# A change to a kernel

A Trainium2 kernel in Tile. Each change is traced through the code before it is run; then its result is given, and at the end why.

## The inputs

From the reference program:

~~~python
D_MODEL = 1024
BATCH = 1
SEQ = 256
DEPTH = 2
HEAD_DIM = 64
ATTN_Q_HEADS = 8
ATTN_KV_HEADS = 2
ATTN_GROUP = ATTN_Q_HEADS // ATTN_KV_HEADS
ATTN_WIDTH = ATTN_Q_HEADS * HEAD_DIM
ATTN_KV_WIDTH = ATTN_KV_HEADS * HEAD_DIM
WINDOW = 128
ATTN_BLOCK = 128
RWKV_HEADS = 8
RWKV_WIDTH = RWKV_HEADS * HEAD_DIM
DECAY_LORA = 64
ICLR_LORA = 64
GATE_LORA = 128
RWKV_SIZES = (RWKV_WIDTH, RWKV_WIDTH, RWKV_WIDTH, DECAY_LORA, ICLR_LORA, GATE_LORA)
RWKV_COLS = sum(RWKV_SIZES)
RWKV_LN_EPS = 64e-5
RET_HEADS = 8
RET_WIDTH = RET_HEADS * HEAD_DIM
RET_CHUNK = 128
ROPE_BASE = 10000.0
N_BRANCH = 3
IN_SIZES = (ATTN_WIDTH, ATTN_KV_WIDTH, ATTN_KV_WIDTH, RWKV_COLS,
            RET_WIDTH, RET_WIDTH, RET_WIDTH, RET_WIDTH, N_BRANCH * D_MODEL)
IN_WIDTH = sum(IN_SIZES)
D_FF = -((-8 * D_MODEL) // (3 * 256)) * 256
NORM_EPS = 1e-6
kernel_name = 'hybrid_swa_rwkv7_retention_block'
_drawn_inputs = setup_inputs
def setup_inputs(seed: int = 0) -> dict:
    key = jax.random.key(seed)
    ks = jax.random.split(key, 25)
    L = DEPTH
    def nrm(k, shape, scale):
        return jax.random.normal(k, shape, jnp.float32) * scale
    return {
        'x': nrm(ks[0], (BATCH, SEQ, D_MODEL), 1.0),
        'norm1_g': 1.0 + nrm(ks[1], (L, D_MODEL), 0.02),
        'w_in': nrm(ks[2], (L, D_MODEL, IN_WIDTH), D_MODEL ** -0.5),
        'attn_q_norm_g': 1.0 + nrm(ks[3], (L, HEAD_DIM), 0.02),
        'attn_k_norm_g': 1.0 + nrm(ks[4], (L, HEAD_DIM), 0.02),
        'attn_sinks': nrm(ks[5], (L, ATTN_Q_HEADS), 0.5),
        'w_attn_o': nrm(ks[6], (L, ATTN_WIDTH, D_MODEL), ATTN_WIDTH ** -0.5),
        'rwkv_shift_mu': jax.random.uniform(ks[7], (L, RWKV_COLS), jnp.float32),
        'rwkv_w0': jax.random.uniform(ks[8], (L, RWKV_WIDTH), jnp.float32, minval=-6.0, maxval=1.0),
        'rwkv_w2': nrm(ks[9], (L, DECAY_LORA, RWKV_WIDTH), 0.1 * DECAY_LORA ** -0.5),
        'rwkv_a0': nrm(ks[10], (L, RWKV_WIDTH), 0.1),
        'rwkv_a2': nrm(ks[11], (L, ICLR_LORA, RWKV_WIDTH), ICLR_LORA ** -0.5),
        'rwkv_g2': nrm(ks[12], (L, GATE_LORA, RWKV_WIDTH), GATE_LORA ** -0.5),
        'rwkv_k_k': 0.85 + nrm(ks[13], (L, RWKV_WIDTH), 0.02),
        'rwkv_k_a': 1.0 + nrm(ks[14], (L, RWKV_WIDTH), 0.02),
        'rwkv_r_k': nrm(ks[15], (L, RWKV_HEADS, HEAD_DIM), 0.1),
        'rwkv_lnx_g': 1.0 + nrm(ks[16], (L, RWKV_WIDTH), 0.02),
        'rwkv_lnx_b': nrm(ks[17], (L, RWKV_WIDTH), 0.02),
        'w_rwkv_o': nrm(ks[18], (L, RWKV_WIDTH, D_MODEL), RWKV_WIDTH ** -0.5),
        'w_ret_o': nrm(ks[19], (L, RET_WIDTH, D_MODEL), RET_WIDTH ** -0.5),
        'w_out': nrm(ks[20], (L, D_MODEL, D_MODEL), D_MODEL ** -0.5),
        'norm2_g': 1.0 + nrm(ks[21], (L, D_MODEL), 0.02),
        'w_ffn_gate': nrm(ks[22], (L, D_MODEL, D_FF), D_MODEL ** -0.5),
        'w_ffn_up': nrm(ks[23], (L, D_MODEL, D_FF), D_MODEL ** -0.5),
        'w_ffn_down': nrm(ks[24], (L, D_FF, D_MODEL), D_FF ** -0.5),
    }
def setup_inputs(seed=0):
    import zlib
    import numpy as np
    out = dict(_drawn_inputs(seed))
    spreads = {}
    factors = {'attn_q_norm_g': 8.0,
     'attn_k_norm_g': 8.0,
     'attn_sinks': 4.004,
     'rwkv_w2': 8.0,
     'rwkv_a0': 3.261,
     'rwkv_k_k': 8.0,
     'rwkv_k_a': 5.838,
     'rwkv_lnx_g': 6.147,
     'rwkv_lnx_b': 6.112}
    for name, (base, spread) in spreads.items():
        noise = np.random.default_rng([zlib.crc32(name.encode()), seed]).standard_normal(out[name].shape)
        drawn = base * np.exp(spread * noise) if base else spread * noise
        out[name] = jnp.asarray(drawn.astype(out[name].dtype))
    for name, factor in factors.items():
        out[name] = (out[name] * factor).astype(out[name].dtype)
    return out
~~~

## The kernel

This version passes the check below. Parts that the changes do not touch are left out, as marked.

~~~python
import heapq
import math
from contextlib import ExitStack, contextmanager
import numpy as np
import concourse.bass as bass
import concourse.tile as tile
from concourse import mybir
from concourse._compat import with_exitstack
F32 = mybir.dt.float32
F32R = mybir.dt.float32r
AF = mybir.ActivationFunctionType
ALU = mybir.AluOpType
AX = mybir.AxisListType
PSUM = bass.MemoryType.PSUM
L = 2
T = 256
D = 1024
H = 8
DFF = 2816
DECAY_C = -0.5 * float(np.exp(-0.5))
NEG = -1e30
NRAW, NWH, NWL, NR, NM, NS, NK = 3, 3, 3, 14, 5, 4, 5
AHEAD = 1
LAT_SAME, LAT_X, LAT_IN, LAT_SIDE, LAT_OUT, LAT_DMA, LAT_ISSUE = 130, 150, 250, 400, 200, 930, 1290
TAU, UCOLD, UWARM, UMIN = 2000, 0.45, 0.75, 0.6
_CONST = {}
# ... lines 27 to 29 left out
    cols = {}
# ... lines 31 to 69 left out
_INS = ["x", "norm1_g", "w_in", "attn_q_norm_g", "attn_k_norm_g", "attn_sinks", "w_attn_o",
# ... lines 71 to 74 left out
    def __init__(self, prog, name, eng):
        self._p, self._n, self._e = prog, name, eng
    def __getattr__(self, method):
        fn = getattr(self._e, method)
        def call(*args, **kw):
            self._p.add(self._n, method, fn, args, kw)
        return call
def _is_ap(a):
    return hasattr(a, "tensor") and hasattr(a, "ap")
class _Pool:
    def __init__(self, name, bufs, pool):
        self.name, self.bufs, self.pool = name, bufs, pool
class Program:
    def __init__(self, nc):
        self.nc, self.ops, self.acc, self.tiles, self.tags, self.bulk = nc, [], {}, {}, {}, False
        self.stream, self.split, self.urgent, self.unit, self.after = 0, False, False, 0, None
        self.bundle = None
    def engine(self, name, eng):
        return _Engine(self, name, eng)
    def tile(self, pool, *a, **k):
        bufs = k.get("bufs", pool.bufs)
        ap = pool.pool.tile(*a, **k)
        key = (pool.name, k.get("tag") or k["name"])
        q = self.stream if self.stream == 1 or pool.name in ("s", "sm", "pss") else 0
        self.tags.setdefault(key, [bufs, {}])[1].setdefault(q, []).append(ap.tensor.name)
        self.tiles[ap.tensor.name] = (key, q)
        return ap
    @contextmanager
    def together(self, share=1.0):
        self.bundle = [None, share]
        yield
        self.bundle = None
    def latest(self, stream):
        return max((i for i, o in enumerate(self.ops) if o["stream"] == stream and not o["bulk"] and o["eng"] == "DVE"), default=None)
    @staticmethod
    def region(ap):
        t = ap.tensor
        row = 1
        for n in t.shape[1:]:
            row *= n
        p0, f0 = divmod(ap.offset, row)
        ext = 0
        for st, n in list(ap.ap)[1:]:
            ext += abs(st) * (n - 1)
        return p0, p0 + list(ap.ap)[0][1], f0, f0 + ext + 1
    def cost(self, eng, method, args, kw, out, ins):
        n = 1
        for _, c in list(out.ap)[1:]:
# ... lines 123 to 130 left out
        src = any(_psum(a) for a in ins)
# ... lines 132 to 154 left out
    def dense(eng, method, args, kw):
        if eng != "PE":
            return 0.0
        a = args[1] if method == "transpose" else kw["lhsT"]
        return a.ap[0][1] / 128.0
# ... lines 160 to 168 left out
        def edge(j, kind):
            if j != i:
                preds[j] = max(preds.get(j, 0), kind)
# ... lines 172 to 203 left out
        self.ops.append(dict(eng=eng, calls=[(fn, args, kw)], preds=preds, touch=set(touched),
                             cost=cost, method=method, bulk=self.bulk and eng == "PE",
                             stream=self.stream, split=self.split, unit=self.unit, dense=self.dense(eng, method, args, kw),
                             urgent=self.urgent or (eng != "PE" and any(self.tiles[t][0][0] == "psg" for t in touched))))
    @staticmethod
    def lat(a, b, bulk=False):
        if a == b:
            return 0 if a in ("PE", "DMA") else LAT_SAME
        if b == "DMA":
            return LAT_ISSUE
        if a == "DMA":
            return LAT_DMA
        if a == "PE":
            return LAT_OUT
        if b == "PE":
            return LAT_IN if bulk else LAT_SIDE
        return LAT_X
# ... lines 221 to 257 left out
        def key(i):
            o = ops[i]
            if o["bulk"]:
                return (3 if util < UMIN else 1, bl[i])
            if o["urgent"]:
                return (4, bl[i])
            if o["split"]:
                if o["eng"] == "DMA":
                    return (3, -o["unit"])
                return (3 if o["unit"] <= cur + AHEAD else 1, -o["unit"])
            return (2, bl[i])
        def push(i):
            heapq.heappush(wait[ops[i]["eng"]], (est[i], i))
# ... lines 271 to 363 left out
    def emit(self, tc):
        order = self.order = self.schedule()
        with tc.manual_schedule():
            for i in order:
                for fn, args, kw in self.ops[i]["calls"]:
                    fn(*args, **kw)
def _psum(a):
    return a.space == PSUM
@with_exitstack
def hybrid_kernel(ctx: ExitStack, tc: tile.TileContext, A: dict, cst_d: bass.AP, out: bass.AP, layers=L):
    nc = tc.nc
    rec = Program(nc)
    TL = rec.tile
    V, S, P, G = rec.engine("DVE", nc.vector), rec.engine("ACT", nc.scalar), rec.engine("PE", nc.tensor), rec.engine("POOL", nc.gpsimd)
    dma = rec.engine("DMA", nc.sync).dma_start
    _, off = _constants()
    NC = cst_d.shape[1]
    pool = lambda name, bufs, **k: _Pool(name, bufs, ctx.enter_context(tc.tile_pool(name=name, bufs=bufs, **k)))
    cp = pool("const", 1)
# ... lines 383 to 397 left out
    RT = lambda shape, name: TL(r_p, shape, F32, tag="r", name=name)
    MT = lambda shape, name: TL(m_p, shape, F32, tag="m", name=name)
    ST = lambda shape, name: TL(s_p, shape, F32, tag="s", name=name)
    KT = lambda shape, name: TL(k_p, shape, F32, tag="k", name=name)
    PG = lambda shape, name: TL(ps_g, shape, F32, tag="g", name=name)
    PS = lambda shape, name: TL(ps_s, shape, F32, tag="s", name=name)
    def bc(ap, shape):
        return ap.to_broadcast(shape)
    def tt(out, a, b, op):
        V.tensor_tensor(out=out, in0=a, in1=b, op=op)
    def stt(out, a, sc, b, op0, op1):
        V.scalar_tensor_tensor(out=out, in0=a, scalar=sc, in1=b, op0=op0, op1=op1)
    def ts(out, a, s1, s2, op0, op1=None):
        if op1 is None:
            V.tensor_scalar(out=out, in0=a, scalar1=s1, scalar2=None, op0=op0)
        else:
            V.tensor_scalar(out=out, in0=a, scalar1=s1, scalar2=s2, op0=op0, op1=op1)
    def act(out, a, f, scale=1.0, bias=0.0, **k):
        S.activation(out=out, in_=a, func=f, scale=scale, bias=bias, **k)
    def mm(out, lhsT, rhs, start=True, stop=True):
        P.matmul(out, lhsT=lhsT, rhs=rhs, start=start, stop=stop)
    HR = (slice(0, 64), slice(64, 128))
    MUL, ADD, SUB, MAX = ALU.mult, ALU.add, ALU.subtract, ALU.max
    x_t = [TL(cp, [128, D], F32, name=f"x{i}") for i in range(2)]
    cst = TL(cp, [128, NC], F32, name="cst")
    def C(name):
        o, n = off[name]
        return cst[:, o:o + n]
    def load_g(src, l):
        g = MT([128, D], "gbc")
        for cb in range(2):
            rec.after = rec.latest(0)
            dma(out=g[:, cb * 512:(cb + 1) * 512], in_=bcast_rows(src, 512, l * D + cb * 512))
        rec.after = None
        return g
    def bcast_rows(src, n, o):
        return bass.AP(tensor=src.tensor, offset=src.offset + o, ap=[[0, 128], [1, n]])
    gbc = MT([128, D], "gbc")
    ni = off["ident"][1]
    for cb in range(2):
        rec.urgent, rec.split, rec.unit = cb == 0, cb == 1, 1.5
        c_ = slice(cb * 512, (cb + 1) * 512)
        dma(out=x_t[0][:, c_], in_=A["x"][0, 0:128, c_])
        dma(out=gbc[:, c_], in_=bcast_rows(A["norm1_g"], 512, cb * 512))
        if cb == 0:
            dma(out=cst[:, :ni], in_=cst_d[:, :ni])
        dma(out=x_t[1][:, c_], in_=A["x"][0, 128:256, c_])
    rec.split = False
    ident = C("ident")
    wcount = [-1]
    def wunit(src, nk, n):
        wcount[0] += 1
        s_, rec.split, rec.stream, rec.unit = rec.stream, True, 0, wcount[0]
        raw = TL(raw_p, [128, nk, n], F32, tag="raw", name="raw", bufs=NRAW)
        dma(out=raw, in_=src.rearrange("(k p) n -> p k n", p=128))
        wh = TL(wh_p, [128, nk, n], F32R, tag="wh", name="wh", bufs=NWH)
        S.copy(wh, raw)
        wl = TL(wl_p, [128, nk, n], F32R, tag="wl", name="wl", bufs=NWL)
        tt(wl, raw, wh.bitcast(F32), SUB)
        rec.split, rec.stream = False, s_
        return wh, wl
    def mm3(ps, xh, xl, wh, wl, first, last):
        mm(ps, xh, wh, first, False)
        mm(ps, xh, wl, False, False)
        mm(ps, xl, wh, False, last)
    def gemm_tok(w, lhs, nkt, n, ps, kt0=0, tot=None, tts=(0, 1)):
        tot = nkt if tot is None else tot
        nk = 1024 // n
        for u in range(0, nkt, nk):
            c = min(nk, nkt - u)
            wh, wl = wunit(w[u * 128:(u + c) * 128, :], c, n)
            for t in tts:
                for k in range(c):
                    kt = kt0 + u + k
                    xh, xl = lhs(kt, t)
                    rec.bulk = True
                    mm3(ps[t][:, :n], xh, xl, wh[:, k, :], wl[:, k, :], kt == 0, kt == tot - 1)
                    rec.bulk = False
    def lhs_of(tiles):
        def f(kt, t):
            h, lo = tiles[kt // 4]
            return (h[:, kt % 4, t * 128:(t + 1) * 128], lo[:, kt % 4, t * 128:(t + 1) * 128])
        return f
    def transposes(dst, src, n=4):
        for j in range(n):
            P.transpose(dst[:, j * 128:(j + 1) * 128], src[:, j * 128:(j + 1) * 128], ident)
    def split(pt, hi, lo):
        S.copy(hi, pt)
        tt(lo, pt, hi.bitcast(F32), SUB)
    def new_norm():
        st = {"ss": TL(sm_p, [128, 4], F32, tag="nss", name="nss"), "tiles": []}
        return st
    def norm_cb(st, cb):
        hi = TL(ht_p, [128, 4, T], F32R, tag="ht", name="hth")
        lo = TL(ht_p, [128, 4, T], F32R, tag="ht", name="htl")
        st["tiles"].append((hi, lo))
    def norm_part(st, g, t, cb):
        hi, lo = st["tiles"][cb]
        xs = x_t[t][:, cb * 512:(cb + 1) * 512]
        xg = ST([128, 512], "xg")
        tt(xg, xs, g[:, cb * 512:(cb + 1) * 512], MUL)
        pt = PS([128, 512], "ptn")
        transposes(pt, xg)
        split(pt.rearrange("p (k t) -> p k t", k=4),
              hi[:, :, t * 128:(t + 1) * 128], lo[:, :, t * 128:(t + 1) * 128])
        jk = ST([128, 512], "jk")
        act(jk, xs, AF.Square, accum_out=st["ss"][:, 2 * t + cb:2 * t + cb + 1])
    def norm_stats(st):
        sq = TL(sm_p, [128, 2], F32, tag="nsq", name="nsq")
        ss3 = st["ss"].rearrange("p (t c) -> p t c", t=2)
        tt(sq.rearrange("p (t o) -> p t o", o=1), ss3[:, :, 0:1], ss3[:, :, 1:2], ADD)
        ts(sq, sq, 1.0 / D, 1e-6, MUL, ADD)
        rs = TL(sm_p, [128, 2], F32, tag="nrs", name="nrs")
        G.tensor_tensor(out=rs, in0=sq, in1=C("mh")[:, :2], op=ALU.pow)
        hrs = TL(sm_p, [128, 2], F32, tag="nhrs", name="nhrs")
        ts(hrs, rs, 0.5, None, MUL)
        st["rs"], st["hrs"] = rs, hrs
    st = new_norm()
    for cb in range(2):
        norm_cb(st, cb)
        for i in range(2):
            norm_part(st, gbc, i, cb)
    dma(out=cst[:, ni:], in_=cst_d[:, ni:])
    norm_stats(st)
    vraw = ST([68, 128], "vraw")
    dma(out=vraw[0:28, :], in_=A["rwkv_shift_mu"].rearrange("l (c p) -> (l c) p", p=128))
    vo = {}
    for i, (nm, key) in enumerate([("w0", "rwkv_w0"), ("a0", "rwkv_a0"), ("kk", "rwkv_k_k"),
                                   ("ka", "rwkv_k_a"), ("rk", "rwkv_r_k")]):
        src = A[key]
        if nm == "rk":
            src = src.rearrange("l h n -> l (h n)")
        dma(out=vraw[28 + 8 * i:36 + 8 * i, :], in_=src.rearrange("l (c p) -> (l c) p", p=128))
        vo[nm] = 28 + 8 * i
    vec = TL(cp, [128, 68], F32, name="vec")
    pv = PS([128, 68], "pv")
    P.transpose(pv, vraw, ident[0:68, 0:68])
    S.copy(vec, pv)
    omu = TL(cp, [128, 28], F32, name="omu")
    ts(omu, vec[:, 0:28], -1.0, 1.0, MUL, ADD)
    hw = TL(cp, [128, 16], F32, name="hw")
    ts(hw, vec[:, 28:44], 0.5, None, MUL)
    nka = TL(cp, [128, 8], F32, name="nka")
    ts(nka, vec[:, vo["ka"]:vo["ka"] + 8], -1.0, None, MUL)
    oka = TL(cp, [128, 8], F32, name="oka")
    ts(oka, vec[:, vo["ka"]:vo["ka"] + 8], -1.0, 1.0, MUL, ADD)
    qng = TL(cp, [128, 2, 2, 64], F32, name="qng")
    snk = TL(cp, [128, 16], F32, name="snk")
    for l in range(L):
        dma(out=qng[:, l, 0, :], in_=bcast_rows(A["attn_q_norm_g"], 64, l * 64))
        dma(out=qng[:, l, 1, :], in_=bcast_rows(A["attn_k_norm_g"], 64, l * 64))
    dma(out=snk, in_=bcast_rows(A["attn_sinks"], 16, 0))
# ... lines 550 to 555 left out
    for l in range(layers):
        w_in = A["w_in"][l]
        hts = st["tiles"]
# ... lines 559 to 562 left out
        dma(out=wa2[0:64, :], in_=A["rwkv_w2"][l])
        dma(out=wa2[64:128, :], in_=A["rwkv_a2"][l])
        dma(out=g2, in_=A["rwkv_g2"][l])
        def proj_tok(c0, n, name):
            ps = [PG([128, n], name) for _ in range(2)]
            gemm_tok(w_in[:, c0:c0 + n], hT, 8, n, ps)
            return ps
# ... lines 570 to 582 left out
        def rope_T(ps, dstT, keep=None):
            for t in range(2):
                t1, t2 = rope(ps, t)
                if keep is not None and t == 0:
                    qr = keep
                else:
                    qr = ST([128, 512], "qr")
                tt(qr, t1, t2, ADD)
                pt = PS([128, 512], "ptr")
                transposes(pt, qr)
                S.copy(dstT[:, :, t * 128:(t + 1) * 128], pt.rearrange("p (k t) -> p k t", k=4))
        rec.stream = 2
# ... lines 595 to 597 left out
        rec.stream = 0
# ... lines 599 to 603 left out
        RB = TL(z_p, [128, T], F32, tag="RB", name="RB", bufs=1)
# ... lines 605 to 614 left out
        for u in (6, 2, 3, 0, 1, 4, 5):
# ... lines 616 to 637 left out
            if u == 6:
# ... lines 639 to 660 left out
                EI = TL(r_p, [128, 4, 4, 65], F32, tag="r", name="EI")
# ... lines 662 to 664 left out
                EN = RT([128, 4, T], "EN")
                act(EN, cum, AF.Exp, scale=-DECAY_C)
                PC = TL(sm_p, [128, 4, 4], F32, tag="PC", name="PC")
                S.copy(PC, EI[:, :, :, 64])
            rec.stream = 0
        ob = []
        def head_sums(src, name):
            ph = PS([128, 2, 4, 2], name)
            for p in range(4):
                for t in range(2):
                    mm(ph[:, t, p, :], src[:, p, t * 128:(t + 1) * 128], C("hsel"))
            return ph
        def rwkv_rest():
# ... lines 678 to 694 left out
            for i in range(2):
                pb = PS([128, 2, T], "pb")
                for j in range(2):
                    p = 2 * i + j
                    mm(pb[:, j, :], sel[:, 2 * p:2 * p + 2, :].rearrange("p a b -> p (a b)"), rin_b)
                for j in range(2):
                    p = 2 * i + j
                    stt(kkn[:, p, :], zk[:, p, :], vcol("kk", p), pb[:, j, :], MUL, MUL)
            k2 = RT([128, 4, T], "k2")
            for p in range(4):
                ts(k2[:, p, :], na[:, p, :], nka[:, l * 4 + p:l * 4 + p + 1], oka[:, l * 4 + p:l * 4 + p + 1], MUL, ADD)
            tt(k2, k2, zk, MUL)
            tt(na, na, kkn, MUL)
            X, BK = [None] * 4, []
            c4 = lambda ap: ap.rearrange("p (c t) -> p c t", c=4)
            for p in range(4):
                if p % 2 == 0:
                    BK.append(RT([128, 2, 4, 2, 64], "BK"))
                X[p] = RT([128, 2, 4, 128], "X")
                bk = BK[p // 2][:, p % 2]
                for par in range(2):
                    r_ = HR[par]
                    tt(bk[r_, :, par, :], c4(na[r_, p, :]), c4(EN[r_, p, :]), MUL)
                    tt(bk[r_, :, 1 - par, :], c4(k2[r_, p, :]), c4(EN[r_, p, :]), MUL)
                    tt(X[p][r_, par, :, 0:64], c4(kkn[r_, p, :]), EI[r_, p, :, 0:64], MUL)
                    tt(X[p][r_, par, :, 64:128], c4(zr[r_, p, :]), EI[r_, p, :, 1:65], MUL)
            GA = RT([128, 4, 4, 64], "GA")
            GR = RT([128, 4, 4, 64], "GR")
            BKT = [RT([128, 2, 4, 128], "BKT") for _ in range(2)]
            for p in range(4):
                bk = BK[p // 2][:, p % 2]
                pgs = [PS([128, 4, 128], "pg") for _ in range(2)]
                with rec.together(0.5):
                    for c in range(4):
                        for par in range(2):
                            r_ = HR[par]
                            mm(pgs[par][:, c, :], bk[r_, c].rearrange("p a b -> p (a b)"), X[p][r_, par, c, :])
                for par in range(2):
                    pg = pgs[par]
                    r_, q_ = HR[par], HR[1 - par]
                    gm = C("gmask")
                    tt(GA[r_, p], pg[r_, :, 0:64], bc(gm[r_, 0:64].unsqueeze(1), [64, 4, 64]), MUL)
                    tt(GR[r_, p], pg[r_, :, 64:128], bc(gm[r_, 64:128].unsqueeze(1), [64, 4, 64]), MUL)
                    tt(X[p][q_, par], pg[q_], bc(gm[q_].unsqueeze(1), [64, 4, 128]), MUL)
                pt = PS([128, 4, 128], "ptb")
                for c in range(4):
                    P.transpose(pt[:, c, :], bk[:, c].rearrange("p a b -> p (a b)"), ident)
                S.copy(BKT[p // 2][:, p % 2], pt)
            Y = RT([128, 32, 32], "Y")
            blk = lambda ap: ap.rearrange("p a c (h t) -> p t h (a c)", h=2)
            V.transpose(Y.rearrange("p t (h q) -> p t h q", h=2), blk(GA))
            Tt = RT([128, 32, 32], "Tt")
            G.memset(Tt, 0.0)
            V.tensor_copy(Tt.rearrange("p j i -> p (j i)")[:, 0:1024:33], bc(C("dlane"), [128, 32]))
            prod = RT([128, 31, 31], "prod")
            for m in range(31):
                n_, w_ = 31 - m, m + 1
                tt(prod[:, 0:n_, 0:w_], bc(Y[:, w_:32, m:m + 1], [128, n_, w_]), bc(Tt[:, m:m + 1, 0:w_], [128, n_, w_]), MUL)
                tt(Tt[:, w_:32, 0:w_], Tt[:, w_:32, 0:w_], prod[:, 0:n_, 0:w_], ADD)
            M = RT([128, 4, 4, 64], "M")
# ... lines 755 to 777 left out
            SV = [RT([128, 2, 4, 2, 64], "SV") for _ in range(2)]
            for t in range(2):
# ... lines 780 to 784 left out
                for c in range(2):
                    r_ = HR[c]
                    for par in range(2):
                        S.copy(SV[t][HR[1 - par], c, :, par, :], pv4[r_, :, par, :])
            for par in range(2):
                G.memset(SV[0][HR[par], 0, :, par, :], 0.0)
            rk = RT([128, 4, T], "rk")
            for p in range(4):
                stt(rk[:, p, :], zr[:, p, :], vcol("rk", p), k2[:, p, :], MUL, MUL)
            pbs = head_sums(rk, "pbs")
            bsum = TL(sm_p, [128, 2, 8], F32, tag="bsum", name="bsum")
            S.copy(bsum.rearrange("p t (a b) -> p t a b", b=2), pbs)
            yT = RT([128, 4, T], "yT")
            ysb = [RT([128, 8, 64], "ysb") for _ in range(2)]
            Sn = None
            for c in range(4):
                t, ci = c // 2, c % 2
                sv = SV[t][:, ci]
                pr = PS([128, 4, 64], "pr")
                for p in range(4):
                    for par in range(2):
                        mm(pr[HR[par], p, :], X[p][:, par, c, 0:64], sv[:, p, par, :])
                RS = ST([128, 4, 64], "RS")
                S.copy(RS, pr)
                py = PS([128, 4, 64], "py")
                with rec.together(0.6):
                    for p in range(4):
                        for par in range(2):
                            mm(py[HR[par], p, :], sv[:, p, par, :], X[p][:, par, c, 64:128], p == 0, False)
                pu = PS([128, 4, 64], "pu")
                for p in range(4):
                    for par in range(2):
                        mm(pu[HR[par], p, :], M[HR[par], p, c, :], RS[HR[par], p, :])
                S.copy(sv[HR[0], :, 0, :], pu[HR[0]])
                S.copy(sv[HR[1], :, 1, :], pu[HR[1]])
                if c < 3:
                    pd = PS([128, 4, 64], "pd")
                    for p in range(4):
                        for par in range(2):
                            mm(pd[HR[par], p, :], BKT[p // 2][:, p % 2, c, 64 * par:64 * par + 64], sv[:, p, par, :])
                    svn = SV[(c + 1) // 2][:, (c + 1) % 2]
                    if c == 0:
                        base = pd
                    else:
                        base = ST([128, 4, 64], "Sb")
                        tt(base, pd, Sn, ADD)
                    for par in range(2):
                        r_ = HR[par]
                        tt(svn[r_, :, par, :], base[r_], bc(PC[r_, :, c:c + 1], [64, 4, 64]), MUL)
                    if c < 2:
                        Sn = TL(sm_p, [128, 4, 64], F32, tag="Sn", name="Sn")
                        tt(Sn, base, bc(PC[:, :, c:c + 1], [128, 4, 64]), MUL)
                with rec.together(0.6):
                    for p in range(4):
                        for par in range(2):
                            mm(py[HR[par], p, :], sv[HR[par], p, par, :], GR[HR[par], p, c, :], False, p == 3)
                S.copy(yT[:, :, c * 64:(c + 1) * 64], py)
            lnx = MT([128, 2, 512], "lnx")
            rec.after = rec.latest(1)
            dma(out=lnx[:, 0, :], in_=bcast_rows(A["rwkv_lnx_g"], 512, l * 512))
            dma(out=lnx[:, 1, :], in_=bcast_rows(A["rwkv_lnx_b"], 512, l * 512))
            rec.after = None
            ob.extend([None, None])
            obh = TL(r_p, [128, 4, T], F32R, tag="r", name="obh")
            obl = TL(r_p, [128, 4, T], F32R, tag="r", name="obl")
            ob[:] = [obh, obl]
            for t in range(2):
                y = ysb[t]
                yf = y.rearrange("p h v -> p (h v)")
                pyt = PS([128, 512], "pyt")
                for p in range(4):
                    P.transpose(pyt[:, p * 128:(p + 1) * 128], yT[:, p, t * 128:(t + 1) * 128], ident)
                py3 = pyt.rearrange("p (h v) -> p h v", h=8)
                mu = TL(sm_p, [128, 8, 1], F32, tag="gmu", name="gmu")
                V.tensor_reduce(out=mu[:, :, 0], in_=py3, axis=AX.X, op=ADD)
                ts(mu, mu, -1.0 / 64, None, MUL)
                tt(y, py3, bc(mu, [128, 8, 64]), ADD)
                sq = ST([128, 8, 64], "gsq")
                act(sq, y, AF.Square)
                vr = TL(sm_p, [128, 8, 1], F32, tag="gvr", name="gvr")
                V.tensor_reduce(out=vr[:, :, 0], in_=sq, axis=AX.X, op=ADD)
                ts(vr, vr, 1.0 / 64, 64e-5, MUL, ADD)
                gr = TL(sm_p, [128, 8, 1], F32, tag="ggr", name="ggr")
                G.tensor_tensor(out=gr[:, :, 0], in0=vr[:, :, 0], in1=C("mh")[:, :8], op=ALU.pow)
                bv = ST([128, 8, 64], "bv")
                tt(bv, vt[:, t, :].rearrange("p (h v) -> p h v", h=8), bc(bsum[:, t, :].unsqueeze(2), [128, 8, 64]), MUL)
                bvf = bv.rearrange("p h v -> p (h v)")
                tt(bvf, bvf, lnx[:, 1, :], ADD)
# ... lines 873 to 879 left out
                transposes(pt, yf)
                split(pt.rearrange("p (k t) -> p k t", k=4), obh[:, :, t * 128:(t + 1) * 128], obl[:, :, t * 128:(t + 1) * 128])
        rec.stream = 1
        rwkv_rest()
        rec.stream = 0
        rec.stream = 3
        psq = proj_tok(0, 512, "aq")
        psk = proj_tok(512, 256, "akv")
        qs = [TL(m_p, [128, 2, 4, 128], F32R, tag="m", name="aqs") for _ in range(2)]
        ks = TL(z_p, [128, 2, T], F32R, tag="aks", name="aks", bufs=1)
        av = []
        for t in range(2):
            q = ST([128, 512], "q_sb")
            kv = TL(z_p, [128, 256], F32, tag="kv", name="kv")
            act(q, psq[t], AF.Copy, scale=rs[:, t:t + 1])
            act(kv, psk[t], AF.Copy, scale=rs[:, t:t + 1])
            av.append(kv)
            sq = ST([128, 512], "asq")
            ss = TL(sm_p, [128, 10], F32, tag="ass", name="ass")
            act(sq, q, AF.Square)
            V.tensor_reduce(out=ss[:, 0:8], in_=sq.rearrange("p (h v) -> p h v", h=8), axis=AX.X, op=ADD)
            sk = ST([128, 128], "ask")
            act(sk, kv[:, 0:128], AF.Square)
            V.tensor_reduce(out=ss[:, 8:10], in_=sk.rearrange("p (h v) -> p h v", h=2), axis=AX.X, op=ADD)
            ts(ss, ss, 1.0 / 64, 1e-6, MUL, ADD)
            rq_ = TL(sm_p, [128, 10], F32, tag="arq", name="arq")
            G.tensor_tensor(out=rq_, in0=ss, in1=C("mh")[:, :10], op=ALU.pow)
            q3 = q.rearrange("p (h v) -> p h v", h=8)
            tt(q3, q3, bc(rq_[:, 0:8].unsqueeze(2), [128, 8, 64]), MUL)
            qn = ST([128, 512], "qn")
            qn4 = qn.rearrange("p (g k v) -> p k g v", g=4, k=2)
            for kvh in range(2):
                tt(qn4[:, kvh], q3[:, kvh * 4:kvh * 4 + 4, :], bc(qng[:, l, 0:1, :], [128, 4, 64]), MUL)
            k3 = kv[:, 0:128].rearrange("p (h v) -> p h v", h=2)
            tt(k3, k3, bc(rq_[:, 8:10].unsqueeze(2), [128, 2, 64]), MUL)
            tt(k3, k3, bc(qng[:, l, 1:2, :], [128, 2, 64]), MUL)
            pt = PS([128, 512], "pta")
            transposes(pt, qn)
# ... lines 918 to 932 left out
        sink = snk[:, l * 8:l * 8 + 8]
        for t in range(2):
# ... lines 935 to 939 left out
            for g0 in range(0, 4, gs):
                for kvh in range(2):
                    pa = PS([128, gs, nk], "pas")
                    for g in range(gs):
                        mm(pa[:, g, :], qs[t][:, kvh, g0 + g, :], ks[:, kvh, 0:nk], True, False)
                        mm(pa[:, g, :], qs[t][:, kvh, g0 + g, :], klz[:, kvh, 0:nk], False, True)
                    tt(sc[kvh][:, g0:g0 + gs, :], pa, bc(am.unsqueeze(1), [128, gs, nk]), ADD)
            for kvh in range(2):
                V.tensor_reduce(out=mx[:, kvh * 4:kvh * 4 + 4], in_=sc[kvh], axis=AX.X, op=MAX)
            nm = TL(sm_p, [128, 8], F32, tag="anm", name="anm")
            stt(nm, mx, 0.125, sink, MUL, MAX)
            es = TL(sm_p, [128, 8], F32, tag="aes", name="aes")
            tt(es, sink, nm, SUB)
            ts(nm, nm, -1.0, None, MUL)
            act(es, es, AF.Exp)
            dn = TL(sm_p, [128, 8], F32, tag="adn", name="adn")
            for h in range(8):
                act(sc[h // 4][:, h % 4, :], sc[h // 4][:, h % 4, :], AF.Exp, scale=0.125,
                    bias=nm[:, h:h + 1], accum_out=dn[:, h:h + 1])
            tt(dn, dn, es, ADD)
            V.reciprocal(out=dn, in_=dn)
            pT = [MT([128, 8, 128], "pT") for _ in range(t + 1)]
            for kvh in range(2):
                for g in range(4):
                    h = kvh * 4 + g
                    act(sc[kvh][:, g, :], sc[kvh][:, g, :], AF.Copy, scale=dn[:, h:h + 1])
                for kc in range(t + 1):
                    pt = PS([128, 4, 128], "ptp")
# ... lines 968 to 980 left out
        rec.stream = 2
# ... lines 982 to 1007 left out
        for par in range(2):
# ... lines 1009 to 1045 left out
        rec.stream = 4
        mix = [TL(x_p, [128, D], F32, tag="mix", name="mix") for _ in range(2)]
        mts = []
        def gates(b, cb, new=ST):
            ps = proj_tok(4608 + b * 1024 + cb * 512, 512, "gt")
            tg = []
            for t in range(2):
                g_ = mix[t][:, cb * 512:(cb + 1) * 512] if b == 0 else new([128, 512], "tg")
                act(g_, ps[t], AF.Tanh, scale=hrs[:, t:t + 1])
                tg.append(g_)
            return tg
        def mix_part(b, w_o, tiles, cb, tg, last=False):
            lhs = lhs_of([tiles])
            ps = [PG([128, 512], "po") for _ in range(2)]
            gemm_tok(w_o[:, cb * 512:(cb + 1) * 512], lhs, 4, 512, ps)
            if last:
                hi = TL(ht_p, [128, 4, T], F32R, tag="ht", name="mth")
                lo = TL(ht_p, [128, 4, T], F32R, tag="ht", name="mtl")
                mts.append((hi, lo))
            for t in range(2):
                m_ = mix[t][:, cb * 512:(cb + 1) * 512]
                stt(tg[t], tg[t], 1.0, ps[t], ADD, MUL)
                if b != 0:
                    tt(m_, m_, tg[t], ADD)
                if last:
                    pt = PS([128, 512], "ptm")
                    transposes(pt, m_)
                    split(pt.rearrange("p (k t) -> p k t", k=4), hi[:, :, t * 128:(t + 1) * 128],
                          lo[:, :, t * 128:(t + 1) * 128])
        wa_o, wr_o = A["w_attn_o"][l], A["w_ret_o"][l]
        ga = [gates(0, cb) for cb in range(2)]
        for cb in range(2):
            mix_part(0, wa_o, (oah, oal), cb, ga[cb])
        for cb in range(2):
# ... lines 1080 to 1082 left out
        for cb in range(2):
            mix_part(1, A["w_rwkv_o"][l], tuple(ob), cb, tgs[cb], True)
        rec.stream = 0
        gbc = load_g(A["norm2_g"], l)
        st = new_norm()
        lhs = lhs_of(mts)
        w_out = A["w_out"][l]
        psx = [[PG([128, 512], "px") for _ in range(2)] for _ in range(2)]
        for kg in range(2):
            for cb in range(2):
                gemm_tok(w_out[kg * 512:(kg + 1) * 512, cb * 512:(cb + 1) * 512], lhs, 4, 512, psx[cb], kt0=4 * kg, tot=8)
                if kg == 1:
                    norm_cb(st, cb)
                    for t in range(2):
                        xs = x_t[t][:, cb * 512:(cb + 1) * 512]
                        stt(xs, psx[cb][t], 0.5, xs, MUL, ADD)
                        norm_part(st, gbc, t, cb)
        norm_stats(st)
        hT2 = lhs_of(st["tiles"])
        rs2 = st["rs"]
        if l + 1 < layers:
            gbc = load_g(A["norm1_g"], l + 1)
        ats = []
        for b in range(6):
            n = min(512, DFF - b * 512)
            pgs = [PG([128, n], "pfg") for _ in range(2)]
            gemm_tok(A["w_ffn_gate"][l][:, b * 512:b * 512 + n], hT2, 8, n, pgs)
            pus = [PG([128, n], "pfu") for _ in range(2)]
            gemm_tok(A["w_ffn_up"][l][:, b * 512:b * 512 + n], hT2, 8, n, pus)
            hi = TL(r_p, [128, n // 128, T], F32R, tag="r", name="ath")
            lo = TL(r_p, [128, n // 128, T], F32R, tag="r", name="atl")
            ats.append((hi, lo))
            for t in range(2):
# ... lines 1116 to 1119 left out
                transposes(pt, sl, n // 128)
                split(pt.rearrange("p (k t) -> p k t", t=128), hi[:, :, t * 128:(t + 1) * 128],
                      lo[:, :, t * 128:(t + 1) * 128])
        lhs = lhs_of(ats)
        wd = A["w_ffn_down"][l]
        psd = [[PG([128, 512], "pd") for _ in range(2)] for _ in range(2)]
        last = l + 1 == layers
        if not last:
            st = new_norm()
        for b in range(6):
            nkt = min(4, 22 - 4 * b)
            for cb in range(2):
                gemm_tok(wd[b * 512:b * 512 + nkt * 128, cb * 512:(cb + 1) * 512], lhs, nkt, 512, psd[cb], kt0=4 * b, tot=22)
                if b == 5:
                    if not last:
                        norm_cb(st, cb)
                    for t in range(2):
                        xs = x_t[t][:, cb * 512:(cb + 1) * 512]
                        tt(xs, psd[cb][t], xs, ADD)
                        if last:
                            dma(out=out[0, t * 128:(t + 1) * 128, cb * 512:(cb + 1) * 512], in_=xs)
                        else:
                            norm_part(st, gbc, t, cb)
        if not last:
            norm_stats(st)
    rec.emit(tc)
def kernel(**inputs):
    import concourse.bacc as _bacc
    import concourse.tile as _tile
    from concourse.bass_utils import run_bass_kernel_spmd as _run
    nc = _bacc.Bacc("TRN2", target_bir_lowering=False, num_devices=1)
    arrays, aps = {}, {}
    for name in _INS:
        a = np.ascontiguousarray(inputs[name])
        arrays[f"in_{name}_dram"] = a
        aps[name] = nc.dram_tensor(f"in_{name}_dram", a.shape, mybir.dt.from_np(a.dtype), kind="ExternalInput").ap()
    c, _ = _constants()
    arrays["in_const_dram"] = c
    cst = nc.dram_tensor("in_const_dram", c.shape, F32, kind="ExternalInput").ap()
    out = nc.dram_tensor("out_0_dram", (1, T, D), F32, kind="ExternalOutput").ap()
# ... lines 1160 to 1164 left out
~~~

## The check

Each version is built for the chip and then run in the instruction-level simulator with its race detector on. The run must end, and the outputs must be finite and agree with the reference within bounds. A version can fail by a data race, a semaphore race, a deadlock, NaN or inf, wrong values, a read of memory that it has not written, or a refusal by the build. The simulator fills memory that was never written with NaN and refuses most reads of bytes that still belong to an earlier tile. Tile gives a tile its slot at its first write; tiles of one tag take their slots in the order in which the code first writes them, while other ready work may be reordered; a deadlock over slots is found when the kernel is built.

## Change 1, to the kernel above

~~~diff
--- before.py
+++ after.py
@@ -423,25 +423,19 @@
     def C(name):
         o, n = off[name]
         return cst[:, o:o + n]
-    def load_g(src, l):
-        g = MT([128, D], "gbc")
-        for cb in range(2):
-            rec.after = rec.latest(0)
-            dma(out=g[:, cb * 512:(cb + 1) * 512], in_=bcast_rows(src, 512, l * D + cb * 512))
-        rec.after = None
-        return g
     def bcast_rows(src, n, o):
         return bass.AP(tensor=src.tensor, offset=src.offset + o, ap=[[0, 128], [1, n]])
-    gbc = MT([128, D], "gbc")
     ni = off["ident"][1]
-    for cb in range(2):
-        rec.urgent, rec.split, rec.unit = cb == 0, cb == 1, 1.5
-        c_ = slice(cb * 512, (cb + 1) * 512)
-        dma(out=x_t[0][:, c_], in_=A["x"][0, 0:128, c_])
-        dma(out=gbc[:, c_], in_=bcast_rows(A["norm1_g"], 512, cb * 512))
-        if cb == 0:
-            dma(out=cst[:, :ni], in_=cst_d[:, :ni])
-        dma(out=x_t[1][:, c_], in_=A["x"][0, 128:256, c_])
+    nraw = ST([16, 128], "nraw")
+    cols = lambda t, cb: dict(out=x_t[t][:, cb * 512:(cb + 1) * 512], in_=A["x"][0, t * 128:(t + 1) * 128, cb * 512:(cb + 1) * 512])
+    rec.urgent = True
+    dma(**cols(0, 0))
+    dma(out=cst[:, :ni], in_=cst_d[:, :ni])
+    dma(out=nraw, in_=A["norm1_g"].rearrange("l (c p) -> (l c) p", p=128))
+    dma(**cols(1, 0))
+    rec.urgent, rec.split, rec.unit = False, True, 1.5
+    dma(**cols(0, 1))
+    dma(**cols(1, 1))
     rec.split = False
     ident = C("ident")
     wcount = [-1]
@@ -484,6 +478,15 @@
     def split(pt, hi, lo):
         S.copy(hi, pt)
         tt(lo, pt, hi.bitcast(F32), SUB)
+    zero = ST([128, 128], "zero")
+    G.memset(zero, 0.0)
+    idle = PS([128, 512], "idle")
+    for _ in range(8):
+        mm(idle[:, 0:128], zero, zero)
+    gain = TL(cp, [128, 16], F32, name="gain")
+    pgn = PS([128, 16], "pgn")
+    P.transpose(pgn, nraw, ident[0:16, 0:16])
+    S.copy(gain, pgn)
     def new_norm():
         st = {"ss": TL(sm_p, [128, 4], F32, tag="nss", name="nss"), "tiles": []}
         return st
@@ -494,12 +497,13 @@
     def norm_part(st, g, t, cb):
         hi, lo = st["tiles"][cb]
         xs = x_t[t][:, cb * 512:(cb + 1) * 512]
-        xg = ST([128, 512], "xg")
-        tt(xg, xs, g[:, cb * 512:(cb + 1) * 512], MUL)
         pt = PS([128, 512], "ptn")
-        transposes(pt, xg)
-        split(pt.rearrange("p (k t) -> p k t", k=4),
-              hi[:, :, t * 128:(t + 1) * 128], lo[:, :, t * 128:(t + 1) * 128])
+        transposes(pt, xs)
+        for j in range(4):
+            gj = g[:, 4 * cb + j:4 * cb + j + 1]
+            h_ = hi[:, j, t * 128:(t + 1) * 128]
+            act(h_, pt[:, j * 128:(j + 1) * 128], AF.Copy, scale=gj)
+            stt(lo[:, j, t * 128:(t + 1) * 128], pt[:, j * 128:(j + 1) * 128], gj, h_.bitcast(F32), MUL, SUB)
         jk = ST([128, 512], "jk")
         act(jk, xs, AF.Square, accum_out=st["ss"][:, 2 * t + cb:2 * t + cb + 1])
     def norm_stats(st):
@@ -516,10 +520,11 @@
     for cb in range(2):
         norm_cb(st, cb)
         for i in range(2):
-            norm_part(st, gbc, i, cb)
+            norm_part(st, gain[:, 0:8], i, cb)
     dma(out=cst[:, ni:], in_=cst_d[:, ni:])
     norm_stats(st)
-    vraw = ST([68, 128], "vraw")
+    vraw = ST([84, 128], "vraw")
+    dma(out=vraw[68:84, :], in_=A["norm2_g"].rearrange("l (c p) -> (l c) p", p=128))
     dma(out=vraw[0:28, :], in_=A["rwkv_shift_mu"].rearrange("l (c p) -> (l c) p", p=128))
     vo = {}
     for i, (nm, key) in enumerate([("w0", "rwkv_w0"), ("a0", "rwkv_a0"), ("kk", "rwkv_k_k"),
@@ -529,9 +534,9 @@
             src = src.rearrange("l h n -> l (h n)")
         dma(out=vraw[28 + 8 * i:36 + 8 * i, :], in_=src.rearrange("l (c p) -> (l c) p", p=128))
         vo[nm] = 28 + 8 * i
-    vec = TL(cp, [128, 68], F32, name="vec")
-    pv = PS([128, 68], "pv")
-    P.transpose(pv, vraw, ident[0:68, 0:68])
+    vec = TL(cp, [128, 84], F32, name="vec")
+    pv = PS([128, 84], "pv")
+    P.transpose(pv, vraw, ident[0:84, 0:84])
     S.copy(vec, pv)
     omu = TL(cp, [128, 28], F32, name="omu")
     ts(omu, vec[:, 0:28], -1.0, 1.0, MUL, ADD)
@@ -705,41 +710,48 @@
                 ts(k2[:, p, :], na[:, p, :], nka[:, l * 4 + p:l * 4 + p + 1], oka[:, l * 4 + p:l * 4 + p + 1], MUL, ADD)
             tt(k2, k2, zk, MUL)
             tt(na, na, kkn, MUL)
-            X, BK = [None] * 4, []
+            X = [None] * 4
             c4 = lambda ap: ap.rearrange("p (c t) -> p c t", c=4)
+            for i in range(2):
+                pp = slice(2 * i, 2 * i + 2)
+                tt(na[:, pp], na[:, pp], EN[:, pp], MUL)
+                tt(EN[:, pp], k2[:, pp], EN[:, pp], MUL)
             for p in range(4):
-                if p % 2 == 0:
-                    BK.append(RT([128, 2, 4, 2, 64], "BK"))
                 X[p] = RT([128, 2, 4, 128], "X")
-                bk = BK[p // 2][:, p % 2]
                 for par in range(2):
                     r_ = HR[par]
-                    tt(bk[r_, :, par, :], c4(na[r_, p, :]), c4(EN[r_, p, :]), MUL)
-                    tt(bk[r_, :, 1 - par, :], c4(k2[r_, p, :]), c4(EN[r_, p, :]), MUL)
                     tt(X[p][r_, par, :, 0:64], c4(kkn[r_, p, :]), EI[r_, p, :, 0:64], MUL)
                     tt(X[p][r_, par, :, 64:128], c4(zr[r_, p, :]), EI[r_, p, :, 1:65], MUL)
             GA = RT([128, 4, 4, 64], "GA")
             GR = RT([128, 4, 4, 64], "GR")
+            gm = C("gmask")
+            for p in range(4):
+                pga, pgk = PS([128, 4, 128], "pg"), PS([128, 4, 128], "pgk")
+                with rec.together(0.6):
+                    for c in range(4):
+                        ck = slice(c * 64, (c + 1) * 64)
+                        for src, dst_ in ((na, (pga, pga)), (EN, (pgk, pgk))):
+                            for par in range(2):
+                                r_ = HR[par]
+                                o_ = r_ if src is na else HR[1 - par]
+                                mm(dst_[par][o_, c, :], src[r_, p, ck], X[p][r_, par, c, :])
+                tt(GA[:, p], pga[:, :, 0:64], bc(gm[:, 0:64].unsqueeze(1), [128, 4, 64]), MUL)
+                tt(GR[:, p], pga[:, :, 64:128], bc(gm[:, 64:128].unsqueeze(1), [128, 4, 64]), MUL)
+                for par in range(2):
+                    q_ = HR[1 - par]
+                    tt(X[p][q_, par], pgk[q_], bc(gm[q_].unsqueeze(1), [64, 4, 128]), MUL)
             BKT = [RT([128, 2, 4, 128], "BKT") for _ in range(2)]
-            for p in range(4):
-                bk = BK[p // 2][:, p % 2]
-                pgs = [PS([128, 4, 128], "pg") for _ in range(2)]
-                with rec.together(0.5):
-                    for c in range(4):
-                        for par in range(2):
-                            r_ = HR[par]
-                            mm(pgs[par][:, c, :], bk[r_, c].rearrange("p a b -> p (a b)"), X[p][r_, par, c, :])
-                for par in range(2):
-                    pg = pgs[par]
-                    r_, q_ = HR[par], HR[1 - par]
-                    gm = C("gmask")
-                    tt(GA[r_, p], pg[r_, :, 0:64], bc(gm[r_, 0:64].unsqueeze(1), [64, 4, 64]), MUL)
-                    tt(GR[r_, p], pg[r_, :, 64:128], bc(gm[r_, 64:128].unsqueeze(1), [64, 4, 64]), MUL)
-                    tt(X[p][q_, par], pg[q_], bc(gm[q_].unsqueeze(1), [64, 4, 128]), MUL)
-                pt = PS([128, 4, 128], "ptb")
-                for c in range(4):
-                    P.transpose(pt[:, c, :], bk[:, c].rearrange("p a b -> p (a b)"), ident)
-                S.copy(BKT[p // 2][:, p % 2], pt)
+            for i in range(2):
+                for src in (na, EN):
+                    pt = PS([128, 2, 2, 128], "ptb")
+                    for j in range(2):
+                        for d in range(2):
+                            P.transpose(pt[:, j, d, :], src[:, 2 * i + j, d * 128:(d + 1) * 128], ident)
+                    for par in range(2):
+                        o_ = HR[par] if src is na else HR[1 - par]
+                        cs = slice(64 * par, 64 * par + 64)
+                        for ci in range(2):
+                            S.copy(BKT[i].rearrange("p j (d c) v -> p j d c v", c=2)[o_, :, :, ci, cs], pt[HR[ci], :, :, cs])
             Y = RT([128, 32, 32], "Y")
             blk = lambda ap: ap.rearrange("p a c (h t) -> p t h (a c)", h=2)
             V.transpose(Y.rearrange("p t (h q) -> p t h q", h=2), blk(GA))
@@ -794,27 +806,27 @@
             pbs = head_sums(rk, "pbs")
             bsum = TL(sm_p, [128, 2, 8], F32, tag="bsum", name="bsum")
             S.copy(bsum.rearrange("p t (a b) -> p t a b", b=2), pbs)
-            yT = RT([128, 4, T], "yT")
             ysb = [RT([128, 8, 64], "ysb") for _ in range(2)]
             Sn = None
             for c in range(4):
                 t, ci = c // 2, c % 2
                 sv = SV[t][:, ci]
+                rr = HR[ci]
                 pr = PS([128, 4, 64], "pr")
                 for p in range(4):
                     for par in range(2):
                         mm(pr[HR[par], p, :], X[p][:, par, c, 0:64], sv[:, p, par, :])
                 RS = ST([128, 4, 64], "RS")
                 S.copy(RS, pr)
-                py = PS([128, 4, 64], "py")
-                with rec.together(0.6):
-                    for p in range(4):
-                        for par in range(2):
-                            mm(py[HR[par], p, :], sv[:, p, par, :], X[p][:, par, c, 64:128], p == 0, False)
+                py = PS([128, 8, 64], "py")
+                for p in range(4):
+                    for par in range(2):
+                        mm(py[rr, 2 * p + par, :], X[p][:, par, c, 64:128], sv[:, p, par, :])
                 pu = PS([128, 4, 64], "pu")
                 for p in range(4):
                     for par in range(2):
                         mm(pu[HR[par], p, :], M[HR[par], p, c, :], RS[HR[par], p, :])
+                S.copy(ysb[t][rr], py[rr])
                 S.copy(sv[HR[0], :, 0, :], pu[HR[0]])
                 S.copy(sv[HR[1], :, 1, :], pu[HR[1]])
                 if c < 3:
@@ -834,11 +846,12 @@
                     if c < 2:
                         Sn = TL(sm_p, [128, 4, 64], F32, tag="Sn", name="Sn")
                         tt(Sn, base, bc(PC[:, :, c:c + 1], [128, 4, 64]), MUL)
-                with rec.together(0.6):
+                yv = ysb[t].rearrange("p (a b) v -> p a b v", b=2)
+                for par in range(2):
+                    py2 = PS([128, 4, 64], "py2")
                     for p in range(4):
-                        for par in range(2):
-                            mm(py[HR[par], p, :], sv[HR[par], p, par, :], GR[HR[par], p, c, :], False, p == 3)
-                S.copy(yT[:, :, c * 64:(c + 1) * 64], py)
+                        mm(py2[rr, p, :], GR[HR[par], p, c, :], sv[HR[par], p, par, :])
+                    tt(yv[rr, :, par, :], yv[rr, :, par, :], py2[rr], ADD)
             lnx = MT([128, 2, 512], "lnx")
             rec.after = rec.latest(1)
             dma(out=lnx[:, 0, :], in_=bcast_rows(A["rwkv_lnx_g"], 512, l * 512))
@@ -851,14 +864,10 @@
             for t in range(2):
                 y = ysb[t]
                 yf = y.rearrange("p h v -> p (h v)")
-                pyt = PS([128, 512], "pyt")
-                for p in range(4):
-                    P.transpose(pyt[:, p * 128:(p + 1) * 128], yT[:, p, t * 128:(t + 1) * 128], ident)
-                py3 = pyt.rearrange("p (h v) -> p h v", h=8)
                 mu = TL(sm_p, [128, 8, 1], F32, tag="gmu", name="gmu")
-                V.tensor_reduce(out=mu[:, :, 0], in_=py3, axis=AX.X, op=ADD)
+                V.tensor_reduce(out=mu[:, :, 0], in_=y, axis=AX.X, op=ADD)
                 ts(mu, mu, -1.0 / 64, None, MUL)
-                tt(y, py3, bc(mu, [128, 8, 64]), ADD)
+                tt(y, y, bc(mu, [128, 8, 64]), ADD)
                 sq = ST([128, 8, 64], "gsq")
                 act(sq, y, AF.Square)
                 vr = TL(sm_p, [128, 8, 1], F32, tag="gvr", name="gvr")
@@ -887,7 +896,7 @@
         psk = proj_tok(512, 256, "akv")
         qs = [TL(m_p, [128, 2, 4, 128], F32R, tag="m", name="aqs") for _ in range(2)]
         ks = TL(z_p, [128, 2, T], F32R, tag="aks", name="aks", bufs=1)
-        av = []
+        av, rqs = [], []
         for t in range(2):
             q = ST([128, 512], "q_sb")
             kv = TL(z_p, [128, 256], F32, tag="kv", name="kv")
@@ -901,11 +910,12 @@
             sk = ST([128, 128], "ask")
             act(sk, kv[:, 0:128], AF.Square)
             V.tensor_reduce(out=ss[:, 8:10], in_=sk.rearrange("p (h v) -> p h v", h=2), axis=AX.X, op=ADD)
-            ts(ss, ss, 1.0 / 64, 1e-6, MUL, ADD)
+            ts(ss[:, 0:8], ss[:, 0:8], 64e-6, None, ADD)
+            ts(ss[:, 8:10], ss[:, 8:10], 1.0 / 64, 1e-6, MUL, ADD)
             rq_ = TL(sm_p, [128, 10], F32, tag="arq", name="arq")
             G.tensor_tensor(out=rq_, in0=ss, in1=C("mh")[:, :10], op=ALU.pow)
             q3 = q.rearrange("p (h v) -> p h v", h=8)
-            tt(q3, q3, bc(rq_[:, 0:8].unsqueeze(2), [128, 8, 64]), MUL)
+            rqs.append(rq_)
             qn = ST([128, 512], "qn")
             qn4 = qn.rearrange("p (g k v) -> p k g v", g=4, k=2)
             for kvh in range(2):
@@ -947,14 +957,15 @@
             for kvh in range(2):
                 V.tensor_reduce(out=mx[:, kvh * 4:kvh * 4 + 4], in_=sc[kvh], axis=AX.X, op=MAX)
             nm = TL(sm_p, [128, 8], F32, tag="anm", name="anm")
-            stt(nm, mx, 0.125, sink, MUL, MAX)
+            tt(nm, mx, rqs[t][:, 0:8], MUL)
+            tt(nm, nm, sink, MAX)
             es = TL(sm_p, [128, 8], F32, tag="aes", name="aes")
             tt(es, sink, nm, SUB)
             ts(nm, nm, -1.0, None, MUL)
             act(es, es, AF.Exp)
             dn = TL(sm_p, [128, 8], F32, tag="adn", name="adn")
             for h in range(8):
-                act(sc[h // 4][:, h % 4, :], sc[h // 4][:, h % 4, :], AF.Exp, scale=0.125,
+                act(sc[h // 4][:, h % 4, :], sc[h // 4][:, h % 4, :], AF.Exp, scale=rqs[t][:, h:h + 1],
                     bias=nm[:, h:h + 1], accum_out=dn[:, h:h + 1])
             tt(dn, dn, es, ADD)
             V.reciprocal(out=dn, in_=dn)
@@ -1083,7 +1094,6 @@
         for cb in range(2):
             mix_part(1, A["w_rwkv_o"][l], tuple(ob), cb, tgs[cb], True)
         rec.stream = 0
-        gbc = load_g(A["norm2_g"], l)
         st = new_norm()
         lhs = lhs_of(mts)
         w_out = A["w_out"][l]
@@ -1096,12 +1106,10 @@
                     for t in range(2):
                         xs = x_t[t][:, cb * 512:(cb + 1) * 512]
                         stt(xs, psx[cb][t], 0.5, xs, MUL, ADD)
-                        norm_part(st, gbc, t, cb)
+                        norm_part(st, vec[:, 68 + 8 * l:76 + 8 * l], t, cb)
         norm_stats(st)
         hT2 = lhs_of(st["tiles"])
         rs2 = st["rs"]
-        if l + 1 < layers:
-            gbc = load_g(A["norm1_g"], l + 1)
         ats = []
         for b in range(6):
             n = min(512, DFF - b * 512)
@@ -1126,9 +1134,9 @@
         last = l + 1 == layers
         if not last:
             st = new_norm()
-        for b in range(6):
-            nkt = min(4, 22 - 4 * b)
-            for cb in range(2):
+        for cb in range(2):
+            for b in range(6):
+                nkt = min(4, 22 - 4 * b)
                 gemm_tok(wd[b * 512:b * 512 + nkt * 128, cb * 512:(cb + 1) * 512], lhs, nkt, 512, psd[cb], kt0=4 * b, tot=22)
                 if b == 5:
                     if not last:
@@ -1139,7 +1147,7 @@
                         if last:
                             dma(out=out[0, t * 128:(t + 1) * 128, cb * 512:(cb + 1) * 512], in_=xs)
                         else:
-                            norm_part(st, gbc, t, cb)
+                            norm_part(st, gain[:, 8 * (l + 1):8 * (l + 2)], t, cb)
         if not last:
             norm_stats(st)
     rec.emit(tc)
~~~

### Trace

1. Hunks in order.
 - Head: `load_g` and `gbc` (tag m) go. `nraw` [16,128] (tag s) and reordered DMAs come.
 - `zero`, `idle`, `gain` [128,16], `pgn`: tags s, PSUM s, const.
 - `norm_part`: transposes `x_t` directly, gain applied per column from PSUM.
 - `vraw`/`vec`: 68 to 84 columns.
 - RWKV: `BK` removed, `na` and `EN` scaled in place; `pga`/`pgk`; `BKT` built by shifted copies.
 - Chain: `yT` and `pyt` removed; `py` is token-major, `py2` per parity, added into `ysb`.
 - Attention: q left unnormalised, `rqs` used as the exp scale.
 - FFN down: loops over `cb` and `b` swapped; norm gains come from `gain`/`vec`.

2. Head DMAs. `cols(0,0)`, `cols(1,0)`, `cols(0,1)`, `cols(1,1)` write all four 512-column halves of the two `x_t`. `cst[:, :ni]` is written before `ident` is used. `rec.urgent` ends False, as the old loop left it, and `rec.split` is reset.

3. Warm-up. `G.memset(zero, 0.0)` fills all 128x128 before eight matmuls read it. `idle[:, 0:128]` lies in one bank, is rewritten with start True and is never read, so its unwritten columns matter to nobody. GpSimd writes SBUF only. Tag s holds `nraw`, `zero`, then `jk` tiles; with NS = 4, and each released after its own accesses, no cycle appears.

4. Gains. Row l*8+c of `nraw` is norm1_g[l, c*128:(c+1)*128], so `gain[p, 8l+c]` is g[l, c*128+p]. The transpose is [16,128] against `ident[0:16,0:16]` into [128,16]. `norm_part` uses column 4*cb+j: at cb=1, j=3 that is 7, and kt = 7 in `lhs_of` is tile 1, index 3. They agree. Layer 1 reads `gain[:, 8:16]`. `vraw[68:84]` becomes `vec[:, 68:84]`; layer 0 takes 68:76 and layer 1 takes 76:84. Older columns stay put, and the 84-row transpose uses a matching identity.

5. Does `norm_part` keep the hi/lo split? `act(h_, ..., AF.Copy, scale=gj)` rounds x*g to F32R, and `stt` gives pt*gj - h_. One PSUM input, one SBUF input and a [128,1] pointer is legal on VectorE. A pointer scale on a Copy already occurs with `rs[:, t:t+1]`. Writes go to SBUF. The squares still use `xs`.

6. In-place scaling. `na[:, pp]` becomes na*EN, then `EN[:, pp]` becomes k2*EN. The first reads EN before the second overwrites it, both on DVE and tracked by region. `k2` itself stays intact for `rk`. No printed line wants the old EN afterwards; lines 755 to 784 are left out in part, so nothing is claimed for them.

7. Gram products. For par=0, na: lhsT partitions 0:64, output `pga[0:64, c]`; par=1: 64:128 into `pga[64:128, c]`. For EN, par=0 goes to `pgk[64:128]` and par=1 to `pgk[0:64]`. In the old stacked operand, slot a=par held na, so na rows landed at `HR[par]` and k rows at `HR[1-par]`. Same placement.
 Do row tiles 0 and 64 meet in one bank? They do, but in different quadrants. The Trainium skill's PSUM page quotes a tiling guide against different row tiles in one bank, while its measured collisions are per bank x quadrant. The printed `pu` matmuls already pair rows 0:64 to outputs 0:64 and rows 64:128 to 64:128 in one bank; `pgk` differs only by crossing. A small doubt stays.
 Each product has start True over its own columns and nothing accumulates later, so cleared bits do no harm.

8. Masks. `GA[:, p]` and `GR[:, p]` read all 128 partitions of `pga`, both halves written. `X[p][q_, par]` is written from `pgk[q_]`: for par=0, partitions 64:128 of plane 0. The matmuls read `X[p][0:64, 0]` and `X[p][64:128, 1]`, so the products do not see masked data.

9. `BKT`. `pt[:, j, d, :]` has time on partitions, with chunk 2d+ci at `HR[ci]`, and channels free. The copy puts `pt[HR[ci], :, :, cs]` at `[o_, :, :, ci, cs]`, shape [64,2,2,64] on both sides. Coverage: na gives (0:64, cols 0:64) and (64:128, cols 64:128); EN gives the two crossed blocks; both ci. The tile is full before `pd` reads it. Copies between partition halves already exist in the `SV` fill.

10. Tag r, NR = 14. Visible live tiles when `BKT` is written: zr, k2, na, EN, four X, GA, GR, two BKT = 12. Before, two BK stood in for na and EN: also 12. Later `yT` disappears. First writes stay in creation order: GA, GR, BKT, Y, and `ysb[0]` at c=0, `ysb[1]` at c=2.

11. Chain. c=0: rr = 0:64, `py[0:64, 2p+par, :]` = X^T sv over K=128, giving [time, value]. The head index is 2p+par. `S.copy(ysb[0][0:64], py[0:64])` precedes the adds. c=1 fills 64:128; c=2 and c=3 fill `ysb[1]`. `sv` is read by `py` before `pu` overwrites its U blocks in code order. `py2[rr, p]` = GR^T U equals the transpose of the old sv^T GR. For c=0, par=1 the operands start at 64 and the output at 0: the TensorE page allows tile (32i, 32j), rows from the operands and columns from the output. Each `py2` has one parity, hence one row tile per bank. `yv[rr, :, par, :]` is [64,4,64], matching `py2[rr]`.
 PSUM tag s order pr, py, pu, pd, py2, py2: each drains without needing a later one.

12. LayerNorm tail. `y` is full for each t, the mean is reduced from it, and the in-place add follows. `pyt` had no other printed reader.

13. Attention. (sum + 64e-6)^-0.5 = 0.125*(mean + 1e-6)^-0.5, so the 0.125 is carried inside rq. rq is positive, hence max(rq*s) = rq*max(s), and -1e30 times rq stays finite and hugely negative. `sink` is compared after scaling, as before. Columns 8:10 keep the old formula for k.
 Slots: both `rq_` tiles now live until the exps. The `sm_p` buffer count is left out; one buffer would let the second `rq_` wait on the exps of t=0, which come after both `rq_` tiles in the code. With two it closes. This is not settled by printed lines.

14. FFN down. Each cb now runs kt 0 to 21 whole: start at kt=0, stop at kt=21. `psd[0]` is first written before `psd[1]`, in creation order. The `ats` tiles (12, within 14) live until cb=1 ends, and the next layer's r tiles need norms that follow it anyway. `xs` for cb=0 changes at b=5, and nothing in cb=1 reads it.

15. Space. `gain` adds 64 B and `vec` 64 B per partition; the total cannot be formed.

16. Weighing. No wrong index, unwritten read or illegal operand was found. The riskiest new access is the crossed write of `pgk` and `py2`, closed by `o_ = r_ if src is na else HR[1 - par]` keeping row tiles in separate quadrants and by one `py2` per parity. The remaining risk is the unseen `sm_p` depth for `arq`. The forecast is a pass.

Verdict before the run: it passes the check (chance of passing: 84 in 100).

### Result

The version passed the check. It also gave the right result on a Trainium2 chip.

## Why change 1 passed

A near version failed with a data race:

~~~text
PsumBankConflict: PSUM bank conflict (core 0): PE WRITE(py_303) and the earlier PE WRITE(py_303) both use PSUM bank 6, partitions 0-31, and nothing orders them: the earlier instruction is PE instruction #1352 and engine PE is only synchronized with PE instructions through #1345. PSUM collision: two Tensor Engine matmuls from different row tiles (stationary operands at SBUF partitions 0 and 64, tiling mode 64x64) write the same PSUM bank quadrant (partitions 0-63 and 0-63) without ordering. The PE array runs different row tiles of one tiling mode concurrently; on trn2 this is NRT error 1004 (PSUM_COLLISION) at 4 or more fp32 columns per matmul and silently wrong sums at 1-2 columns.
[cut]
~~~

From that version to this one (the hunks that bear on the fault; 7 others are left out):

~~~diff
--- before.py
+++ after.py
@@ -822,9 +822,10 @@
                 for p in range(4):
                     for par in range(2):
-                        mm(py[rr, 2 * p + par, :], X[p][:, par, c, 64:128], sv[:, p, par, :], p == 0 and par == 0, False)
+                        mm(py[rr, 2 * p + par, :], X[p][:, par, c, 64:128], sv[:, p, par, :])
                 pu = PS([128, 4, 64], "pu")
                 for p in range(4):
                     for par in range(2):
                         mm(pu[HR[par], p, :], M[HR[par], p, c, :], RS[HR[par], p, :])
+                S.copy(ysb[t][rr], py[rr])
                 S.copy(sv[HR[0], :, 0, :], pu[HR[0]])
                 S.copy(sv[HR[1], :, 1, :], pu[HR[1]])
@@ -846,8 +847,10 @@
                         Sn = TL(sm_p, [128, 4, 64], F32, tag="Sn", name="Sn")
                         tt(Sn, base, bc(PC[:, :, c:c + 1], [128, 4, 64]), MUL)
-                for p in range(4):
-                    for par in range(2):
-                        mm(py[rr, 2 * p + par, :], GR[HR[par], p, c, :], sv[HR[par], p, par, :], False, p == 3 and par == 1)
-                S.copy(ysb[t][rr], py[rr])
+                yv = ysb[t].rearrange("p (a b) v -> p a b v", b=2)
+                for par in range(2):
+                    py2 = PS([128, 4, 64], "py2")
+                    for p in range(4):
+                        mm(py2[rr, p, :], GR[HR[par], p, c, :], sv[HR[par], p, par, :])
+                    tt(yv[rr, :, par, :], yv[rr, :, par, :], py2[rr], ADD)
             lnx = MT([128, 2, 512], "lnx")
             rec.after = rec.latest(1)
~~~

The easiest place to break was the intra-chunk term of the output. Once `py` is token-major, both parities must land on partitions `rr`, while their operands `GR[HR[par], p, c, :]` and `sv[HR[par], p, par, :]` start at partition 0 or 64.

The near version accumulated both parities into one tile: `mm(py[rr, 2 * p + par, :], GR[HR[par], p, c, :], ...)`. The message reports two PE writes of `py_303` in bank 6, stationary operands at partitions 0 and 64, tiling mode 64x64, both on partitions 0-63, with nothing ordering them. The pair is likely two such neighbouring matmuls of a chunk with `ci` = 0. Disjoint columns do not help, because the rule, given by the message and the PSUM page, goes by bank and quadrant.

This version creates `py2 = PS([128, 4, 64], "py2")` inside `for par in range(2)`. Each bank then receives one row tile, and VectorE adds it into `yv[rr, :, par, :]`. The `py` products contract over all 128 partitions and keep their own bank.

The kernel before the change was protected by `py[HR[par], p, :]`, which gave each row tile its own quadrants. The same holds for `pga` and, crossed by `o_ = r_ if src is na else HR[1 - par]`, for `pgk`.

The trace in hindsight. The forecast was right. Step 11 decided it: "Each `py2` has one parity, hence one row tile per bank", and step 7 gave the quadrant argument for `pgk`. The recounts hold: 12 visible r tiles before and after, 64 B each for `gain` and `vec`, 12 `ats` tiles under 14, kt 0 to 21.

The result settles the doubt of step 7 over crossed row tiles in one bank, for this program in the simulator and in the chip run, and the `arq` slot doubt of step 13. Step 13's slot part rested on the left-out `sm_p` depth; steps 6 and 10 cover only the printed readers and tiles.

To carry over. When a matmul output is re-oriented so that operands at partitions 0 and 64 write the same output partitions, check that two row tiles of one tiling mode never share a PSUM bank quadrant without ordering, disjoint columns included; giving each its own PSUM tile, as here, is one cure.
